# A change to a kernel

A Trainium2 kernel in raw Bass. Each change is traced through the code before it is run; then its result is given, and at the end why.

## The inputs

From the reference program:

~~~python
D_MODEL = 1024
BATCH = 1
SEQ = 256
DEPTH = 2
MEM_LEN = 256
EPS = 1e-6
Q_BLOCK = 128
A_HEADS = 8
A_QK_DIM = 64
A_V_DIM = 2 * A_QK_DIM
A_WIDTH = A_HEADS * A_V_DIM
B_WIDTH = D_MODEL // 2
CONV_W = 3
C_HEADS = 12
C_DIM = 128
C_WIDTH = C_HEADS * C_DIM
X_HEADS = 4
X_DIM = 128
X_WIDTH = X_HEADS * X_DIM
EVEN_MIX = A_WIDTH + B_WIDTH + X_WIDTH
ODD_MIX = C_WIDTH + X_WIDTH
EVEN_IN = 4 * A_WIDTH + 4 * B_WIDTH + 2 * X_WIDTH
ODD_IN = 4 * C_WIDTH + C_HEADS + 2 * X_WIDTH
DEPTH_2 = 1
GRID_W = 64
CTX_LEN = 256
HEAD_DIM = 64
ATTN_HEADS = 8
ATTN_KV_HEADS = 2
GQA_GROUP = ATTN_HEADS // ATTN_KV_HEADS
RET_HEADS = 8
ATTN_WIDTH = ATTN_HEADS * HEAD_DIM
KV_WIDTH = ATTN_KV_HEADS * HEAD_DIM
RET_WIDTH = RET_HEADS * HEAD_DIM
MIX_WIDTH = ATTN_WIDTH + RET_WIDTH
IN_PROJ_WIDTH = ATTN_WIDTH + 2 * KV_WIDTH + 4 * RET_WIDTH
FFN_HIDDEN = -(-8 * D_MODEL // (3 * 256)) * 256
N_MOD = 6
QBLOCK = 128
RET_CHUNK = 128
ROPE_BASE = 10000.0
ATTN_SCALE = HEAD_DIM ** -0.5
def setup_inputs(seed=0):
    out = dict(first_inputs(seed))
    for name, value in second_inputs(seed + 1).items():
        if name != "x":
            out[name + "_2"] = value
    return out
def setup_inputs(seed=0):
    import zlib
    import numpy as np
    out = dict(_drawn_inputs(seed))
    spreads = {}
    factors = {'e_norm_g': 3.112,
     'e_a_q_norm_g': 8.0,
     'e_a_k_norm_g': 8.0,
     'e_a_out_norm_g': 7.789,
     'e_b_conv_b': 8.0,
     'e_x_q_norm_g': 8.0,
     'e_x_k_norm_g': 8.0,
     'e_mem_norm_g': 8.0,
     'o_norm_g': 8.0,
     'o_c_q_norm_g': 8.0,
     'o_c_k_norm_g': 8.0,
     'o_x_q_norm_g': 8.0,
     'o_x_k_norm_g': 8.0,
     'o_mem_norm_g': 8.0,
     'g_post_mix_2': 200.0,
     'g_pre_ffn_2': 86.31,
     'g_post_ffn_2': 190.879,
     'q_norm_g_2': 64.0,
     'k_norm_g_2': 64.0,
     'ctx_2': 3.382,
     'c_ctx_2': 3.86,
     'b_mod_2': 8.0,
     'g_pre_mix_2': 8.0,
     'ret_decay_fwd_2': 8.0,
     'ret_decay_bwd_2': 8.0}
    for name, (base, spread) in spreads.items():
        noise = np.random.default_rng([zlib.crc32(name.encode()), seed]).standard_normal(out[name].shape)
        drawn = base * np.exp(spread * noise) if base else spread * noise
        out[name] = __import__('jax').numpy.asarray(drawn.astype(out[name].dtype))
    for name, factor in factors.items():
        out[name] = (out[name] * factor).astype(out[name].dtype)
    return out
~~~

## The kernel

This version passes the check below. Parts that the changes do not touch are left out, as marked.

~~~python
import math
from contextlib import ExitStack
import numpy as np
import concourse.bass as bass
from concourse import mybir
F32 = mybir.dt.float32
F32R = mybir.dt.float32r
ACT = mybir.ActivationFunctionType
ALU = mybir.AluOpType
AX = mybir.AxisListType
P = 128
D = 1024
T = 256
NT = T // P
KT = D // P
CW = 512
SUBK = 2
RAWK = 4
RAW_SLOTS, SPLIT_SLOTS, LEAD = 3, 4, 3
# ... lines 20 to 22 left out
EVEN_Y, ODD_Y, MIX_Y = 2048, 2048, 1024
BIG = -1e30
ROW = dict(e_norm=0, e_mem=8, o_norm=16, o_mem=24, pre_mix=32, pre_ffn=40, b_mod=48, c=96, c_ctx=104,
           conv_w=112, conv_b=124)
ROW2 = dict(aq=0, ak=1, aon=2, exq=3, exk=4, cq=5, ck=6, oxq=7, oxk=8)
CONST = {}
# ... lines 29 to 31 left out
    parts = {
        "ident": np.eye(P, dtype=np.float32),
        "tri": (p <= t).astype(np.float32),
        "dist": np.concatenate([np.where(p >= t[:, :P], p - t[:, :P], 1e34),
                                np.where(p + P >= t, p + P - t, 1e34)], axis=1).astype(np.float32),
    }
    pos = np.arange(T).reshape(NT, P).T.astype(np.float32)
    parts["expo"] = np.concatenate([pos + 1, T - pos, T - 1 - pos, pos], axis=1)
    at, out = 0, []
# ... lines 41 to 44 left out
    first = np.concatenate(out, axis=1)
    j = np.arange(T).reshape(NT, P).T[:, :, None]
    i = np.arange(T)[None, None, :]
    ret = np.concatenate([np.maximum(i - j, 0).reshape(P, -1), np.maximum(j - i, 0).reshape(P, -1),
                          (0.125 * (1 + (i == j))).reshape(P, -1)], axis=1).astype(np.float32)
    tok = np.arange(T)
# ... lines 51 to 56 left out
    return first, ret, np.ascontiguousarray(np.concatenate([cc, ss], axis=1))
class Step:
    def __init__(self, kind, panel=None, sub=None, h=None, src=None, dst=None, waits=(), xn=None, ready=None,
# ... lines 60 to 62 left out
                 v_evac=None, g=None, rope_done=None, qfb=None, prev_o=None, qkT_sb=None, m_ready=None,
                 am_ready=None, ret_sb=None, gate_ready=None):
        self.kind, self.on, self.free = kind, {}, {}
        self.panel, self.sub, self.h, self.src, self.dst, self.waits = panel, sub, h, src, dst, waits
        self.xn, self.ready, self.key, self.scale, self.bias, self.half = xn, ready, key, scale, bias, half
        self.tile, self.gs, self.c, self.h_evac, self.gate = tile, gs, c, h_evac, gate
        self.gate_tile, self.tiles, self.prev_s, self.part = gate_tile, tiles, prev_s, part
        self.what, self.after, self.rows, self.chunk, self.u, self.ctx = what, after, rows, chunk, u, ctx
        self.prev, self.mod_read, self.bias_done, self.which, self.mod_sb = prev, mod_read, bias_done, which, mod_sb
        self.v_evac, self.g, self.rope_done, self.qfb, self.prev_o = v_evac, g, rope_done, qfb, prev_o
        self.qkT_sb, self.m_ready, self.am_ready, self.ret_sb = qkT_sb, m_ready, am_ready, ret_sb
        self.gate_ready = gate_ready
class Panel:
# ... lines 76 to 84 stand in the diff
class Head:
    def __init__(self, type, g, j, tile, ready, gain=None, rows=None, part=0, base=0, kT_sb=None):
        self.type, self.g, self.j, self.tile, self.ready = type, g, j, tile, ready
        self.gain, self.rows, self.part, self.base, self.kT_sb = gain, rows, part, base, kT_sb
class Plan:
    def __init__(self):
        self.steps = []
        self.count = {}
        self.subs = []
        self.busy = {}
        self.acc_uses = 0
        self.src = {}
        self.tile_ready = {}
# ... lines 98 to 103 stand in the diff
            st.on[n] = self.count[n]
    def step(self, kind, **kw):
        st = Step(kind, **kw)
        self.steps.append(st)
        return st
    def uses(self, st, bank, by):
        st.free[bank] = self.busy.get(bank)
        self.busy[bank] = (by, st.on[by])
    def next_acc(self, st, by):
        st.acc = self.acc_uses % 2
# ... lines 114 to 120 stand in the diff
                 "gate": ("tanh_ready", "gate_ready"), "conv_h": ("v_evac",), "conv_c": ("conv_u",),
                 "conv_b": ("v_evac",), "conv_z": ("tanh_ready", "gate_ready"),
# ... lines 123 to 126 left out
                 "mix": ("v_evac",), "ffa": ("tanh_ready", "gate_ready"), "ffb": ("ytmp_ready", "yhi_ready", "y_ready")}
        frees = {"norm": "qk_evac", "copy": "v_evac", "gate": "gate_ready", "conv_h": "v_evac", "conv_c": "conv_u",
# ... lines 129 to 164 stand in the diff
        while self.later:
            p = min(self.later)
            for make in self.later.pop(p):
                make()
    def norm_rows(self, src, dst, *waits):
        st = self.step("rows_norm", src=src, dst=dst, waits=waits)
        self.tick(st, "sq_ready", "ms_ready", "rstd_ready", "rows_ready")
        self.uses(st, "scr", "sq_ready")
        return st
    def transposed(self, xn, ready, key, scale, bias=None):
        for half in range(2):
            st = self.step("rows_T", xn=xn, ready=ready, key=key, scale=scale, bias=bias, half=half)
            self.tick(st, "rt_ps", "rt_hi", "rt_lo")
            if bias is not None:
                self.tick(st, "rt_tmp")
                self.uses(st, "scr", "rt_lo")
            self.next_acc(st, "rt_tmp" if bias is not None else "rt_lo")
        self.src[key] = ("rt_lo", st.on["rt_lo"])
# ... lines 183 to 197 stand in the diff
            by = "s_rd" if kind in "AC" else "exp_ready"
            banks = {"A": ("s0", "s1"), "G": ("s0", "s1")}.get(kind, (f"s{h.n % 2}",))
            h.banks = banks
            for b in banks:
                self.uses(h.f2, b, by)
        def f3(part=0):
            st = self.step("PT", h=h, part=part)
            st.p_ready = h.f2.on["p_ready"]
            st.prev_o = self.count.get("o_ps", 0)
            self.tick(st, "PT_ps", "PT_sb")
# ... lines 208 to 213 stand in the diff
            if kind == "A":
                self.tick(h.f4, "sq_ready", "ms_ready", "rstd_ready", "on_ready")
                self.uses(h.f4, "o", "on_ready")
                self.uses(h.f4, "scr", "sq_ready")
            elif kind == "G":
                self.tick(h.f4, "yhi_ready", "y_ready")
                self.uses(h.f4, "o", "y_ready")
# ... lines 221 to 333 stand in the diff
            s = pl.step("forget_rows", g=g, prev=pl.count.get("s_rd", 0))
# ... lines 335 to 389 stand in the diff
    st.v_evac = pl.count["v_evac"]
    if stop == 3:
        pl.step("store")
        return finish(pl)
    pl.load("post_ffn", after=pl.count["o_ps"])
# ... lines 395 to 410 stand in the diff
    pl.tick(st, "sq_ready", "ms_ready", "rstd_ready", "post_done")
    pl.uses(st, "scr", "sq_ready")
# ... lines 413 to 445 stand in the diff
    made = 0
# ... lines 447 to 451 left out
    for st in pl.steps:
# ... lines 453 to 462 left out
    for st in out:
        if st.kind == "split":
            sub = st.sub
            if sub.k0 % RAWK == 0:
                nk = min(RAWK, sub.panel.kts - sub.k0)
# ... lines 468 to 476 left out
    pl.steps, pl.raws = out, raws
# ... lines 478 to 487 left out
def program(nc, w, out, stop=None):
    first_c, ret_c, rope_c = constants()
    pl = make_plan(stop)
    ctx = ExitStack()
    with ctx:
# ... lines 493 to 506 left out
        g2 = sb("g2", [P, 3072])
        zhi = sb("zhi", [P, 6, T], F32R, at=g2_at)
        zlo = sb("zlo", [P, 6, T], F32R, at=g2_at + 6 * T * 4)
        g0, g1 = sb("g0", [P, 3072]), sb("g1", [P, 3072])
        gates = sb("gates", [P, 16, T])
# ... lines 512 to 514 left out
        qkT = sb("qkT", [P, 2, T])
        ytmp = sb("ytmp", [P, T])
        scr = sb("scr", [P, 1024])
# ... lines 518 to 527 left out
        gain = {n: sb("gain_" + n, [P, 1]) for n in ("A", "ex", "C", "ox", "aon")}
# ... lines 529 to 549 left out
        ident = const("ident")
# ... lines 551 to 559 left out
        qfb = g2[:, 0:2048].rearrange("p (t h f d) -> p t h f d", t=NT, h=8, f=2)
# ... lines 561 to 567 left out
        ret = g0[:, 0:1024].rearrange("p (t n) -> p t n", t=NT)
# ... lines 569 to 572 left out
        acc = ctx.enter_context(nc.psum_tensor("acc", [P, 4, CW], F32))
        spsum = ctx.enter_context(nc.psum_tensor("spsum", [P, 2, CW], F32))
# ... lines 575 to 580 stand in the diff
            return acc[:, 2 * a:2 * a + 2, :].rearrange("p b (c t) -> p (b c) t", t=T)[:, 0:n, :]
# ... lines 582 to 587 left out
        def y_part(k0, n, lo, p0=0, p1=P):
# ... lines 589 to 601 left out
        def _(sp):
# ... lines 603 to 627 left out
            for r in pl.raws:
# ... lines 629 to 631 left out
                src = w[r.w][r.row:r.row + r.nk * P, r.col:r.col + r.ncols].rearrange("(k p) n -> p k n", p=P)
# ... lines 633 to 642 left out
        def _(pe):
            mm, tr = nc.tensor.matmul, nc.tensor.transpose
            def wait(pair):
                if pair:
                    pe.wait_ge(S[pair[0]], pair[1])
            def sub(st):
                s, pan = st.sub, st.sub.panel
                for pair in s.waits:
# ... lines 651 to 654 left out
                if pan.orient == "tok":
                    for t in range(NT):
# ... lines 657 to 663 stand in the diff
                            last = mm(o, lo, whi[:, slot, k, 0:pan.ncols], start=False, stop=z)
                else:
                    for c in range(pan.ncols // P):
# ... lines 667 to 673 stand in the diff
                            last = mm(o, wh, lo, start=False, stop=z, skip_group_check=True)
                last.then_inc(S["sub_done"], 1)
            def setup(st):
                pe.wait_ge(S["loaded_first"], n_first)
                tr(tp[:, 0:P], rows1, ident)
                mm(tp[:, P:P + 16], rows2, ident[0:16, 0:16], is_transpose=True).then_inc(S["cols_ps"], 1)
            def rows_T(st):
                wait(st.free["acc"])
                pe.wait_ge(S["rows_ready"], st.ready)
# ... lines 683 to 687 left out
                last.then_inc(S["rt_ps"], 1)
# ... lines 689 to 787 left out
            def ctx_state(st):
                pe.wait_ge(S["kfb_ready"], st.on["kfb_ready"])
                wait(st.free["o"])
                v = grp("g2", 1).rearrange("p (t n) -> p t n", t=NT)
                for h in range(8):
                    for t in range(NT):
                        last = mm(opsum[:, h * 64:(h + 1) * 64], kfb[:, t, h, :, :], v[:, t, h * 64:(h + 1) * 64],
                                  start=t == 0, stop=t == NT - 1)
                last.then_inc(S["state_ps"], 1)
# ... lines 797 to 803 left out
            def ret_T(st):
# ... lines 805 to 807 left out
                for i in (0, 1):
                    src = grp("g1", i).rearrange("p (t n) -> p t n", t=NT)
                    for t in range(NT):
                        last = tr(tp[:, i * T + t * P:i * T + (t + 1) * P], src[:, t, st.h * 64:st.h * 64 + P], ident)
                last.then_inc(S["qkT_ps"], 1)
            def ret_T2(st):
                wait(st.free["tp"])
                pe.wait_ge(S["qfb_ready"], st.qfb)
# ... lines 816 to 818 left out
                last.then_inc(S["qkT_ps"], 1)
            def ret_scores(st):
                pe.wait_ge(S["qkT_sb"], st.qkT_sb)
                wait(st.free[f"s{st.h % 2}"])
                p0 = (st.h % 2) * 64
                for j in range(NT):
                    last = mm(spsum[:, st.h % 2, j * T:(j + 1) * T], qkT[p0:p0 + 64, 1, j * P:(j + 1) * P],
                              qkT[p0:p0 + 64, 0, :], start=True, stop=True)
                last.then_inc(S["s_ps"], 1)
            def ret_pv(st):
                pe.wait_ge(S["am_ready"], st.am_ready)
                wait(st.free["o"])
                v = grp("g1", 2).rearrange("p (t n) -> p t n", t=NT)[:, :, st.h * 64:(st.h + 1) * 64]
                for i in range(NT):
                    o = opsum[:, i * 64:(i + 1) * 64]
                    for j in range(NT):
                        mm(o, am[:, st.h % 2, j * T + i * P:j * T + (i + 1) * P], v[:, j, :], start=j == 0, stop=False)
                    last = mm(o, qfbT[:, st.h % 2, i * P:(i + 1) * P], sfb[:, st.h, :], start=False, stop=True)
# ... lines 837 to 846 stand in the diff
                    "gqa_kT": gqa_kT, "ret_T": ret_T, "ret_T2": ret_T2, "ret_scores": ret_scores, "ret_pv": ret_pv,
# ... lines 848 to 855 left out
            def wait(pair):
                if pair and pair[1] > 0:
                    act.wait_ge(S[pair[0]], pair[1])
# ... lines 859 to 979 left out
                    nc.scalar.copy(yhi[b:b + 64, h.tile, :], opsum[b:b + 64, 0:T]).then_inc(S["yhi_ready"], 1)
                else:
                    wait(("ytmp_ready", st.on["ytmp_ready"]))
                    nc.scalar.copy(yhi[:, h.tile, :], ytmp[:, :]).then_inc(S["yhi_ready"], 1)
            def oT(st):
                wait(("ytmp_ready", st.on["ytmp_ready"]))
                nc.scalar.copy(yhi[:, st.h.tile, :], ytmp[:, :]).then_inc(S["yhi_ready"], 1)
# ... lines 987 to 992 left out
            def ctx_state(st):
                wait(("state_ps", 1))
                nc.scalar.mul(sfb, opsum[:, :].rearrange("p (h d) -> p h d", h=8), 0.125).then_inc(S["state_sb"], 1)
# ... lines 996 to 1014 left out
            def ret_decay(st):
                wait(("m_arg", st.on["m_arg"]))
                f(dmat[:, st.h % 2, :], dmat[:, st.h % 2, :], ACT.Exp).then_inc(S["m_exp"], 1)
# ... lines 1018 to 1021 left out
            def ret_norm(st):
                wait(("ret_mid", 1))
                before_squares(st)
                f(scr[:, :], g0[:, 0:1024], ACT.Square).then_inc(S["sq_ready"], 1)
                wait(("ytmp_ready", st.on["ytmp_ready"]))
                nc.scalar.copy(yhi[:, 4:8, :], scr[:, :].rearrange("p (k t) -> p k t", t=T))\
                    .then_inc(S["yhi_ready"], 1)
# ... lines 1029 to 1052 left out
        def _(dve):
            tt, ts, stt = nc.vector.tensor_tensor, nc.vector.tensor_scalar, nc.vector.scalar_tensor_tensor
            chain = [0]
            def wait(pair):
                if pair and pair[1] > 0:
                    dve.wait_ge(S[pair[0]], pair[1])
# ... lines 1059 to 1174 left out
            def scores(st):
# ... lines 1176 to 1212 left out
                else:
                    parts = [p2[:, 0, :], p2[:, 1, :]]
# ... lines 1215 to 1221 left out
            def to_lo(st, tile):
                wait(("yhi_ready", st.on["yhi_ready"]))
                tt(ylo[:, tile, :], ytmp[:, :], yhi[:, tile, :].bitcast(F32), ALU.subtract).then_inc(S["y_ready"], 1)
            def pv(st):
                h = st.h
                if h.type == "A":
                    wait(("sq_ready", st.on["sq_ready"]))
# ... lines 1229 to 1233 left out
                elif h.type == "G":
                    wait(("yhi_ready", st.on["yhi_ready"]))
                    b = h.base
                    tt(ylo[b:b + 64, h.tile, :], opsum[b:b + 64, 0:T], yhi[b:b + 64, h.tile, :].bitcast(F32),
# ... lines 1238 to 1248 stand in the diff
            def mod(st):
                raw_wait(dve, st.raw)
                if st.u == 0:
                    wait(("cum_out", 16))
                for k in range(RAWK):
                    for v in range(2 if st.ctx else 1):
                        c = scol[:, 8 * v + RAWK * st.u + k:8 * v + RAWK * st.u + k + 1]
                        src = raw[:, st.raw.i % RAW_SLOTS, k, :]
                        if st.u == 0 and k == 0:
                            ins = ts(macc[:, v, :], src, c, None, ALU.mult)
                        else:
                            ins = stt(macc[:, v, :], src, c, macc[:, v, :], ALU.mult, ALU.add)
                        if k == RAWK - 1 and v == (1 if st.ctx else 0):
                            ins.then_inc(S["mod_read"], 1)
                            wait(("mod_read", st.on["mod_read"]))
                        elif v == (1 if st.ctx else 0):
                            link(ins)
            def mod_bias(st):
                wait(("bias_in", 16 * st.on["bias_in"]))
                tt(macc[0:1, 0, :], macc[0:1, 0, :], macc[0:1, 1, :], ALU.add).then_inc(S["bias_done"], 1)
            def mod_out(st):
# ... lines 1270 to 1360 left out
            def decayed(dst, src, e, done):
# ... lines 1362 to 1365 left out
                last.then_inc(S[done], 1)
            def ctx_state(st):
                wait(("dec_exp", 1))
                wait(("v_evac", st.v_evac))
                decayed(kfb, grp("g2", 0), 2, "kfb_ready")
            def ret_q(st):
                wait(("state_ps", 1))
                wait(("rope_done", st.rope_done))
                decayed(qfb, grp("g1", 0), 0, "qfb_ready")
            def ret_decay(st):
# ... lines 1376 to 1381 stand in the diff
                wait(("s_ps", st.on["s_ps"]))
                wait(("m_ready", st.m_ready))
                wait(("o_ps", st.prev_o))
                tt(am[:, st.h % 2, :], spsum[:, st.h % 2, :], dmat[:, st.h % 2, :], ALU.mult)\
                    .then_inc(S["am_ready"], 1)
            def ret_norm(st):
                r = heads_of(g0[:, 0:1024], 16, 64)
                mean = stat(st, 0)[:, 0:16]
                wait(("ret_sb", st.ret_sb))
                link(nc.vector.tensor_reduce(mean, r, AX.X, ALU.add))
                link(ts(mean, mean, 1.0 / 64, None, ALU.mult))
                tt(r, r, across(mean, [P, 16, 64]), ALU.subtract).then_inc(S["ret_mid"], 1)
                wait(("sq_ready", st.on["sq_ready"]))
                link(nc.vector.tensor_reduce(stat(st, 0)[:, 0:16], heads_of(scr[:, :], 16, 64), AX.X, ALU.add))
                mean_rstd(st, 16, 64)
                tt(r, r, across(stat(st, 2)[:, 0:16], [P, 16, 64]), ALU.mult).then_inc(S["rn_ready"], 1)
# ... lines 1398 to 1404 stand in the diff
                wait(("sq_ready", st.on["sq_ready"]))
                mean_rstd(st, NT, D)
                wait(("mod_sb", st.mod_sb))
# ... lines 1408 to 1412 left out
            def evac_ffb(st):
                dve.wait_ge(S["sub_done"], st.done)
                wait(st.free["scr"])
                n = len(st.tiles)
                z = scr[:, 0:n * T].rearrange("p (k t) -> p k t", t=T)
                wait(("gate_ready", st.gate))
# ... lines 1419 to 1423 left out
            does = {"setup": setup, "split": split, "rows_norm": rows_norm, "rows_T": rows_T, "evac_norm": evac_norm,
# ... lines 1425 to 1436 left out
        def _(pool):
            def wait(pair):
                if pair and pair[1] > 0:
                    pool.wait_ge(S[pair[0]], pair[1])
# ... lines 1441 to 1461 left out
            def load(st):
                wait(("o_ps", st.after))
                wait(("rt_ps", st.rows))
# ... lines 1465 to 1467 left out
                elif st.what == "ctx":
                    pool.dma_start(rows_of["g2"], w["ctx_2"].rearrange("b (t p) d -> p (b t) d", p=P)).then_inc(s, 16)
                elif st.what == "rope":
                    pool.dma_start(g2[:, 2048:2304], w["const_rope"]).then_inc(s, 16)
# ... lines 1472 to 1475 left out
                else:
# ... lines 1477 to 1483 stand in the diff
            def ret_decay(st):
                wait(("m_exp", st.on["m_exp"]))
                m = dmat[:, st.h % 2, :]
# ... lines 1487 to 1493 stand in the diff
                    does[st.kind](st)
# ... lines 1495 to 1513 left out
    named.update(const_first=first_c, const_ret=ret_c, const_rope=rope_c)
# ... lines 1515 to 1523 left out
~~~

## The check

Each version is built for the chip and then run in the instruction-level simulator with its race detector on. The run must end, and the outputs must be finite and agree with the reference within bounds. A version can fail by a data race, a semaphore race, a deadlock, NaN or inf, wrong values, a read of memory that it has not written, or a refusal by the build. The simulator fills memory that was never written with NaN and refuses most reads of bytes that still belong to an earlier tile.

## Change 1, to the kernel above

~~~diff
--- before.py
+++ after.py
@@ -76,9 +76,9 @@
     def __init__(self, w, col, ncols, src, orient, kts):
         self.w, self.col, self.ncols, self.src, self.orient, self.kts = w, col, ncols, src, orient, kts
 class Sub:
-    def __init__(self, i, panel, k0, nk, waits):
+    def __init__(self, i, panel, k0, nk, first, last, waits):
         self.i, self.panel, self.k0, self.nk, self.waits = i, panel, k0, nk, waits
-        self.last = k0 + nk >= panel.kts
+        self.first, self.last = first, last
 class Load:
     def __init__(self, i, w, row, nk, col, ncols, read):
         self.i, self.w, self.row, self.nk, self.col, self.ncols, self.read = i, w, row, nk, col, ncols, read
@@ -98,6 +98,9 @@
         self.later = {}
         self.pos = 0
         self.heads = 0
+        self.gated = {}
+        self.chunks = []
+        self.pending = {}
     def tick(self, st, *names):
         for n in names:
             self.count[n] = self.count.get(n, 0) + 1
@@ -114,7 +117,7 @@
         st.free["acc"] = self.busy.get(("acc", st.acc))
         self.busy[("acc", st.acc)] = (by, st.on[by])
         self.acc_uses += 1
-    def panel(self, w, col, ncols, src, evac, orient="tok", kts=KT, **kw):
+    def panel(self, w, col, ncols, src, evac, orient="tok", kts=KT, opened=False, order=None, **kw):
         pan = Panel(w, col, ncols, src, orient, kts)
         ev = Step("evac_" + evac, panel=pan, **kw)
         ticks = {"norm": ("sq_ready", "ms_ready", "rstd_ready", "qk_evac"), "copy": ("v_evac",),
@@ -129,36 +132,50 @@
                  "conv_b": "v_evac", "conv_z": "gate_ready", "resid": "resid_done", "forget": "forget_in",
                  "rope": "rope_done", "normrope": "norm_mid", "ctxkv": "v_evac", "latkv": "v_evac",
                  "mix": "v_evac", "ffa": "gate_ready", "ffb": "ytmp_ready"}
+        pan.ev, pan.ticks, pan.frees = ev, ticks[evac], frees[evac]
         pan.acc = self.acc_uses % 2
         pan.free_acc = self.busy.get(("acc", pan.acc))
         self.acc_uses += 1
-        for k0 in range(0, kts, SUBK):
-            nk = min(SUBK, kts - k0)
+        pan.done = 0
+        if not opened:
+            for a, b in order or [(0, kts)]:
+                self.parts(pan, a, b)
+        return ev
+    def parts(self, pan, first, end):
+        for k0 in range(first, end, SUBK):
+            nk = min(SUBK, end - k0)
+            first = pan.done == 0
+            pan.done += nk
             waits = []
-            if k0 == 0:
+            if first:
                 waits += [pan.free_acc] if pan.free_acc else []
-                waits += [self.src[src]] if src in self.src else []
-            if src == "y":
+                waits += [self.src[pan.src]] if pan.src in self.src else []
+            if pan.src == "y":
                 waits.append(("y_ready", max(self.tile_ready[k] for k in range(k0, k0 + nk))))
-            sub = Sub(len(self.subs), pan, k0, nk, waits)
+            sub = Sub(len(self.subs), pan, k0, nk, first, pan.done == pan.kts, waits)
             self.subs.append(sub)
             self.steps.append(Step("sub", sub=sub))
             if sub.last:
+                ev = pan.ev
                 ev.done, ev.acc = len(self.subs), pan.acc
-                self.tick(ev, *ticks[evac])
-                self.busy[("acc", pan.acc)] = (frees[evac], ev.on[frees[evac]])
-                scr_by = {"norm": "ms_ready", "rope": "rope_done", "normrope": "rope_done", "ctxkv": "rope_done",
-                          "latkv": "rope_done", "ffb": "y_ready"}.get(evac)
+                self.tick(ev, *pan.ticks)
+                self.busy[("acc", pan.acc)] = (pan.frees, ev.on[pan.frees])
+                scr_by = {"evac_norm": "ms_ready", "evac_rope": "rope_done", "evac_normrope": "rope_done",
+                          "evac_ctxkv": "rope_done", "evac_latkv": "rope_done", "evac_ffb": "y_ready"}.get(ev.kind)
                 if scr_by:
                     self.uses(ev, "scr", scr_by)
                 self.steps.append(ev)
+                if ev.kind in ("evac_gate", "evac_conv_z"):
+                    for k in range(ev.tile, ev.tile + pan.ncols // P):
+                        self.gated[k] = ev.on["gate_ready"]
+                if ev.dst:
+                    assert not self.pending.get(ev.dst[0]), ev.dst
+                if ev.kind == "evac_ffb":
+                    for k in ev.tiles:
+                        self.tile_ready[k] = ev.on["y_ready"]
             for make in self.later.pop(self.pos, []):
                 make()
             self.pos += 1
-        if evac == "ffb":
-            for k in kw["tiles"]:
-                self.tile_ready[k] = ev.on["y_ready"]
-        return ev
     def at(self, pos, make):
         self.later.setdefault(max(pos, self.pos), []).append(make)
     def flush(self):
@@ -183,15 +200,16 @@
     def head(self, h, pos):
         h.n = self.heads
         self.heads += 1
+        self.pending[h.g] = self.pending.get(h.g, 0) + 1
         kind = h.type
         def f1():
             h.f1 = self.step("qkT", h=h, prev_s=self.count.get("s_ps", 0))
             self.tick(h.f1, "qkT_ps", "qkT_sb")
             self.uses(h.f1, "tp", "qkT_sb")
-        def f2():
+        def f2(transposes_due=0):
             h.f2 = self.step("scores", h=h)
             h.f2.qkT_sb = self.count["qkT_sb"]
-            h.f2.prev_pt = self.count.get("PT_ps", 0)
+            h.f2.prev_pt = self.count.get("PT_ps", 0) + transposes_due
             self.tick(h.f2, "s_ps", "mx_ready", "exp_ready", "p_ready")
             if kind in "AC":
                 self.tick(h.f2, "s_rd")
@@ -208,6 +226,7 @@
             self.uses(st, "tp", "PT_sb")
             h.f3 = st
         def f4():
+            self.pending[h.g] -= 1
             h.f4 = self.step("pv", h=h)
             h.f4.PT_sb = h.f3.on["PT_sb"]
             self.tick(h.f4, "o_ps")
@@ -221,113 +240,140 @@
                 self.tile_ready[h.tile] = h.f4.on["y_ready"]
             else:
                 self.tick(h.f4, "ytmp_ready", "yhi_ready", "y_ready")
+                h.f4.gate_ready = self.gated[h.tile]
                 self.uses(h.f4, "o", "ytmp_ready")
                 self.tile_ready[h.tile] = h.f4.on["y_ready"]
         def f5():
             h.f5 = self.step("oT", h=h)
             h.f5.on_ready = h.f4.on["on_ready"]
+            h.f5.gate_ready = self.gated[h.tile]
             self.tick(h.f5, "oT_ps", "ytmp_ready", "yhi_ready", "y_ready")
             self.uses(h.f5, "tp", "ytmp_ready")
             self.tile_ready[h.tile] = h.f5.on["y_ready"]
-        if kind != "G" or h.part == 0:
-            self.at(pos + 1, f1)
-        self.at(pos + 2, f2)
-        self.at(pos + 4, f3)
-        if kind == "G":
-            self.at(pos + 4, lambda: f3(1))
-        self.at(pos + 5, f4)
+        def due(at, make):
+            if pos is not None:
+                self.at(pos + at, make)
+        due(1, f1)
+        due(2, f2)
+        due(5 if kind == "A" else 4, f3)
+        due(6 if kind == "A" else 5, f4)
         if kind == "A":
-            self.at(pos + 7, f5)
-        return pos + 4
+            due(8, f5)
+        return f1, f2, f3, f4
+    def grouped(self, heads, pos):
+        fs = [self.head(h, None) for h in heads]
+        def beside(i):
+            if i > 0:
+                fs[i - 1][2](0)
+            if i < len(heads):
+                fs[i][1](i > 0)
+            if i > 0:
+                fs[i - 1][2](1)
+            if i + 1 < len(heads) and heads[i + 1].part == 0:
+                fs[i + 1][0]()
+            if i > 0:
+                fs[i - 1][3]()
+        self.at(pos, fs[0][0])
+        for i in range(len(heads) + 1):
+            self.at(pos + 1 + i, lambda i=i: beside(i))
+        return pos + 1 + len(heads)
     def residual(self):
         return [(n, self.count[n]) for n in ("resid_done", "post_done") if n in self.count]
     def load(self, what, after=0, rows=0):
         st = self.step("load", what=what, after=after, rows=rows)
         self.tick(st, "loaded_" + what)
         return st
-    def mod(self, chunk, ctx, gate):
-        prev = self.count.get("mod_ps", 0)
-        for u in range(KT // RAWK):
+    def mod(self, pos, chunk, ctx=False, gate=False):
+        pos = max(pos, self.pos) + max(pos, self.pos) % 2
+        def read(u):
+            if u == 0 and gate:
+                st = self.step("mod_bias_in", chunk=chunk, prev=self.count.get("mod_ps", 0))
+                self.tick(st, "bias_in")
             st = self.step("mod", chunk=chunk, u=u, ctx=ctx)
             self.tick(st, "mod_read")
-        if gate:
-            st = self.step("mod_bias", chunk=chunk, prev=prev)
-            self.tick(st, "bias_in", "bias_done")
-        st = self.step("mod_out", chunk=chunk, ctx=ctx, gate=gate, mod_read=self.count["mod_read"],
-                       bias_done=self.count.get("bias_done", 0))
-        self.tick(st, "mod_ps", "mod_sb")
-        self.uses(st, "tp", "mod_sb")
-        return st
+        def out():
+            if gate:
+                st = self.step("mod_bias", chunk=chunk)
+                st.on["bias_in"] = self.count["bias_in"]
+                self.tick(st, "bias_done")
+            st = self.step("mod_out", chunk=chunk, ctx=ctx, gate=gate, mod_read=self.count["mod_read"],
+                           bias_done=self.count.get("bias_done", 0))
+            self.tick(st, "mod_ps", "mod_sb")
+            self.uses(st, "tp", "mod_sb")
+            self.chunks.append(chunk)
+        self.at(pos, lambda: read(0))
+        self.at(pos + 2, lambda: read(1))
+        self.at(pos + 4, out)
+        return pos + 6
 def make_plan(stop=None):
     pl = Plan()
+    def heads(kind, g, evs, base, n, tile0, gap=4, **kw):
+        ready = [(s, e.on[s]) for e in evs for s in ("qk_evac", "v_evac") if s in e.on]
+        for j in range(n):
+            pl.head(Head(kind, g, j, tile0 + j, ready, **kw), base)
+            base += gap
+        return base
     pl.step("setup")
     st = pl.norm_rows("g0", "g0", ("loaded_g0", 16))
     pl.transposed("g0", st.on["rows_ready"], "x", ROW["e_norm"])
     stm = pl.norm_rows("h", "h", ("loaded_h", 16))
     pl.transposed("h", stm.on["rows_ready"], "side", ROW["e_mem"])
-    def heads(kind, g, evs, base, n, tile0, **kw):
-        ready = []
-        for e in evs:
-            for s in ("qk_evac", "v_evac", "rope_done"):
-                if s in e.on:
-                    ready.append((s, e.on[s]))
-        for j in range(n):
-            base = pl.head(Head(kind, g, j, tile0 + j, ready, **kw), base)
-        return base
     W = "e_w_in"
+    evs = [pl.panel(W, 0, CW, "x", "norm", gs=64, dst=("g0", 0)),
+           pl.panel(W, 1024, CW, "x", "norm", gs=64, dst=("g0", 1)),
+           pl.panel(W, 2048, CW, "x", "copy", dst=("g0", 2))]
+    b = heads("A", "g0", evs, pl.pos, 4, 0)
     pl.panel(W, 3072, CW, "x", "gate", "col", tile=0)
+    evs = [pl.panel(W, 512, CW, "x", "norm", gs=64, dst=("g1", 0)),
+           pl.panel(W, 1536, CW, "x", "norm", gs=64, dst=("g1", 1)),
+           pl.panel(W, 2560, CW, "x", "copy", dst=("g1", 2))]
+    b = heads("A", "g1", evs, max(b, pl.pos), 4, 4)
     pl.panel(W, 3584, CW, "x", "gate", "col", tile=4)
-    e0 = [pl.panel(W, 0, CW, "x", "norm", gs=64, dst=("g0", 0)),
-          pl.panel(W, 1024, CW, "x", "norm", gs=64, dst=("g0", 1)),
-          pl.panel(W, 2048, CW, "x", "copy", dst=("g0", 2))]
-    b = heads("A", "g0", e0, pl.pos, 4, 0)
-    e1 = [pl.panel(W, 512, CW, "x", "norm", gs=64, dst=("g1", 0)),
-          pl.panel(W, 1536, CW, "x", "norm", gs=64, dst=("g1", 1)),
-          pl.panel(W, 2560, CW, "x", "copy", dst=("g1", 2))]
+    evs = [pl.panel(W, 6144, CW, "x", "norm", gs=128, dst=("g0", 0)),
+           pl.panel("e_w_mem_kv", 0, CW, "side", "norm", gs=128, dst=("g0", 1)),
+           pl.panel("e_w_mem_kv", CW, CW, "side", "copy", dst=("g0", 2))]
+    b = heads("X", "g0", evs, max(b, pl.pos), 4, 12, gain="ex")
     pl.panel(W, 6656, CW, "x", "gate", "col", tile=12)
-    b = heads("A", "g1", e1, max(b, pl.pos), 4, 4)
     ch = pl.panel(W, 4096, CW, "x", "conv_h", "col")
     pl.panel(W, 4608, CW, "x", "conv_c", "col", h_evac=ch.on["v_evac"])
-    ex = [pl.panel(W, 6144, CW, "x", "norm", gs=128, dst=("g0", 0)),
-          pl.panel("e_w_mem_kv", 0, CW, "side", "norm", gs=128, dst=("g0", 1)),
-          pl.panel("e_w_mem_kv", CW, CW, "side", "copy", dst=("g0", 2))]
-    b = heads("X", "g0", ex, max(b, pl.pos), 4, 12, gain="ex")
-    pl.transposed("h", stm.on["rows_ready"], "side", ROW["o_mem"])
     pl.panel(W, 5120, CW, "x", "conv_b", "col")
     ev = pl.panel(W, 5632, CW, "x", "conv_z", "col", tile=8)
     st = pl.step("conv", gate=ev.on["gate_ready"], v_evac=pl.count["v_evac"])
     pl.tick(st, "ytmp_ready", "yhi_ready", "y_ready")
     for k in range(8, 12):
         pl.tile_ready[k] = st.on["y_ready"]
-    eo = [pl.panel("o_w_mem_kv", 0, CW, "side", "norm", gs=128, dst=("g1", 1)),
-          pl.panel("o_w_mem_kv", CW, CW, "side", "copy", dst=("g1", 2))]
-    pl.flush()
+    pl.transposed("h", stm.on["rows_ready"], "side", ROW["o_mem"])
     pl.load("x", rows=pl.count["rt_ps"])
     for c in range(2):
         pl.panel("e_w_out", c * CW, CW, "y", "resid", kts=EVEN_Y // P, c=c)
+    assert not pl.later
     if stop == 1:
         pl.step("store")
         return finish(pl)
     st = pl.norm_rows("h", "gates", *pl.residual())
+    evs = [pl.panel("o_w_mem_kv", CW, CW, "side", "copy", dst=("g1", 2))]
     pl.transposed("gates", st.on["rows_ready"], "x", ROW["o_norm"])
+    evs.append(pl.panel("o_w_mem_kv", 0, CW, "side", "norm", gs=128, dst=("g1", 1)))
+    pl.tile_ready = {}
     W = "o_w_in"
     pl.panel(W, 6144, 12, "x", "forget")
     st = pl.step("forget_sum")
     pl.tick(st, "logf_ready", "cum_ps", "cum_sb", "cum_sb2", "cum_out")
     pl.uses(st, "o", "cum_sb2")
-    eo.append(pl.panel(W, 6156, CW, "x", "norm", gs=128, dst=("g1", 0)))
+    evs.append(pl.panel(W, 6156, CW, "x", "norm", gs=128, dst=("g1", 0)))
+    b = heads("X", "g1", evs, pl.pos, 4, 12, gain="ox")
     pl.panel(W, 6668, CW, "x", "gate", "col", tile=12)
-    b = heads("X", "g1", eo, pl.pos, 4, 12, gain="ox")
-    mods = [(0, True, False), (1, True, False), (2, True, False), (3, True, False)]
+    m = pl.pos
+    for chunk in range(4):
+        m = pl.mod(m, chunk, ctx=True) + 2
     for g in range(3):
         buf = ("g2", "g0", "g1")[g]
-        pl.panel(W, 4608 + CW * g, CW, "x", "gate", "col", tile=4 * g)
-        if g >= 1:
-            pl.mod(*mods.pop(0))
         evs = [pl.panel(W, CW * g, CW, "x", "norm", gs=128, dst=(buf, 0)),
                pl.panel(W, 1536 + CW * g, CW, "x", "norm", gs=128, dst=(buf, 1))]
-        if g >= 1:
-            pl.mod(*mods.pop(0))
+        if g == 2:
+            assert not pl.pending["g2"]
+            pl.load("ctx", after=pl.count["o_ps"])
+            pl.load("rope", after=pl.count["o_ps"])
         evs.append(pl.panel(W, 3072 + CW * g, CW, "x", "copy", dst=(buf, 2)))
         masked = {}
         def make_rows(g=g, masked=masked):
@@ -335,55 +381,67 @@
             pl.tick(s, "rows_in", "mask0", "mask1")
             masked["mask1"] = s.on["mask1"]
         b = max(b, pl.pos)
-        pl.at(b, make_rows)
+        pl.at(b - 1, make_rows)
         b = heads("C", buf, evs, b, 4, 4 * g, rows=masked)
-    pl.load("ctx", after=pl.count["o_ps"])
-    st = pl.norm_rows("g2", "g2", ("loaded_ctx", 16))
+        if g == 2:
+            st = pl.norm_rows("g2", "g2", ("loaded_ctx", 16))
+            pl.step("rope_tables")
+        pl.panel(W, 4608 + CW * g, CW, "x", "gate", "col", tile=4 * g)
+    assert pl.chunks == [0, 1, 2, 3] and not pl.pending["g0"]
     pl.step("mod_cols", which="mix", mod_sb=pl.count["mod_sb"])
     pl.transposed("g2", st.on["rows_ready"], "side", "ctx_A", "ctx_B")
-    pl.load("rope", after=pl.count["o_ps"])
-    pl.step("rope_tables")
-    W = "w_in_2"
-    pl.panel(W, 512, 256, "side", "ctxkv")
-    pl.panel(W, 1280, CW, "side", "copy", dst=("g2", 0))
-    pl.panel(W, 1792, CW, "side", "copy", dst=("g2", 1))
-    pl.flush()
+    pl.load("post_mix", after=pl.count["o_ps"])
+    m = pl.pos
+    for chunk in range(4, 10):
+        m = pl.mod(m, chunk, gate=chunk < 6)
+    V = "w_in_2"
+    pl.panel(V, 512, 256, "side", "ctxkv")
+    pl.panel(V, 1280, CW, "side", "copy", dst=("g2", 0))
     for c in range(2):
-        pl.panel("o_w_out", c * CW, CW, "y", "resid", kts=ODD_Y // P, c=c)
+        pl.panel("o_w_out", c * CW, CW, "y", "resid", kts=ODD_Y // P, c=c, order=[(12, 16), (0, 12)])
+    assert not any(pl.pending.values())
     if stop == 2:
+        pl.flush()
         pl.step("store")
         return finish(pl)
     pl.load("ret", after=pl.count["o_ps"])
-    pl.load("post_mix", after=pl.count["o_ps"])
+    st = pl.norm_rows("h", "gates", *pl.residual())
     pl.step("decays")
-    st = pl.step("ctx_state")
-    pl.tick(st, "kfb_ready", "state_ps", "state_sb")
-    st.v_evac = pl.count["v_evac"]
-    pl.uses(st, "o", "state_sb")
-    st = pl.norm_rows("h", "gates", *pl.residual())
+    pl.panel(V, 1792, CW, "side", "copy", dst=("g2", 1))
+    v_evac = pl.count["v_evac"]
     pl.transposed("gates", st.on["rows_ready"], "x", "mix_A", "mix_B")
-    evs = [pl.panel(W, 512, 256, "x", "latkv"), pl.panel(W, 0, CW, "x", "normrope")]
-    st = pl.step("gqa_kT", ready=[("rope_done", evs[0].on["rope_done"])])
+    def ctx_state():
+        st = pl.step("ctx_state", v_evac=v_evac)
+        pl.tick(st, "kfb_ready", "state_ps", "state_sb")
+        pl.uses(st, "o", "state_sb")
+    pl.at(pl.pos + 1, ctx_state)
+    pl.tile_ready = {}
+    lat = pl.panel(V, 512, 256, "x", "latkv")
+    q = pl.panel(V, 0, CW, "x", "normrope")
+    st = pl.step("gqa_kT", ready=[("rope_done", lat.on["rope_done"])])
     pl.tick(st, "kT_ps", "kT_sb")
     pl.uses(st, "tp", "kT_sb")
-    kT_sb = st.on["kT_sb"]
-    b = pl.pos
-    ready = [("rope_done", evs[1].on["rope_done"]), ("v_evac", evs[0].on["v_evac"])]
+    ready = [("rope_done", q.on["rope_done"]), ("v_evac", lat.on["v_evac"])]
+    gqa = []
     for j in range(4):
         for part in range(2):
             hd = part * 4 + j
-            b = pl.head(Head("G", "g0", j, hd // 2, ready, part=part, base=(hd % 2) * 64, kT_sb=kT_sb), b)
-    rq = [pl.panel(W, 768, CW, "x", "rope", dst=("g1", 0)),
-          pl.panel(W, 1280, CW, "x", "rope", dst=("g1", 1)),
-          pl.panel(W, 1792, CW, "x", "copy", dst=("g1", 2))]
-    pl.panel(W, 2304, CW, "x", "gate", "col", tile=4)
-    for a in ((4, False, True), (5, False, True), (6, False, False), (7, False, False), (8, False, False),
-              (9, False, False)):
-        pl.mod(*a)
+            gqa.append(Head("G", "g0", j, hd // 2, ready, part=part, base=(hd % 2) * 64, kT_sb=st.on["kT_sb"]))
+    pl.grouped(gqa, pl.pos + 1)
+    rq = [pl.panel(V, 768, CW, "x", "rope", dst=("g1", 0)),
+          pl.panel(V, 1280, CW, "x", "rope", dst=("g1", 1)),
+          pl.panel(V, 1792, CW, "x", "copy", dst=("g1", 2))]
+    assert not pl.pending["g0"]
+    retention(pl, rq, pl.pos)
+    pl.panel(V, 2304, CW, "x", "gate", "col", tile=4)
+    outs = [pl.panel("w_out_2", c * CW, CW, "y", "mix", kts=MIX_Y // P, c=c, opened=True) for c in range(2)]
+    for o in outs:
+        pl.parts(o.panel, 0, 4)
     pl.flush()
-    retention(pl, rq)
-    for c in range(2):
-        pl.panel("w_out_2", c * CW, CW, "y", "mix", kts=MIX_Y // P, c=c)
+    for o in outs:
+        pl.parts(o.panel, 4, 8)
+    assert pl.chunks == list(range(10))
+    pl.tile_ready = {}
     st = pl.step("post", which=0, mod_sb=pl.count["mod_sb"])
     pl.tick(st, "sq_ready", "ms_ready", "rstd_ready", "post_done")
     pl.uses(st, "scr", "sq_ready")
@@ -395,16 +453,13 @@
     st = pl.norm_rows("h", "gates", *pl.residual())
     pl.step("mod_cols", which="ffn", mod_sb=pl.count["mod_sb"])
     pl.transposed("gates", st.on["rows_ready"], "x", "ffn_A", "ffn_B")
+    pl.mod(pl.mod(pl.pos + 8, 10, gate=True), 11, gate=True)
     for j in range(0, FFN, CW):
         n = min(CW, FFN - j)
         slot = (j // CW) % 2
         a = pl.panel("w_ffn_in", j, n, "x", "ffa", "col", tile=4 * slot)
         pl.panel("w_ffn_in", FFN + j, n, "x", "ffb", "col", gate_tile=4 * slot, gate=a.on["gate_ready"],
                  tiles=list(range(j // P, (j + n) // P)))
-        if j == CW:
-            pl.mod(10, False, True)
-        if j == 2 * CW:
-            pl.mod(11, False, True)
     for c in range(2):
         pl.panel("w_ffn_out", c * CW, CW, "y", "mix", kts=FFN // P, c=c)
     st = pl.step("post", which=1, mod_sb=pl.count["mod_sb"])
@@ -413,33 +468,55 @@
     st.v_evac = pl.count["v_evac"]
     pl.step("store")
     return finish(pl)
-def retention(pl, rq):
-    st = pl.step("ret_q", rope_done=pl.count["rope_done"])
-    pl.tick(st, "qfb_ready")
+def retention(pl, rq, pos):
     ready = [("rope_done", rq[1].on["rope_done"]), ("v_evac", rq[2].on["v_evac"])]
-    for h in range(8):
-        m = pl.step("ret_decay", h=h)
-        pl.tick(m, "m_arg", "m_exp", "m_ready")
-        if h % 2 == 0:
-            a = pl.step("ret_T", h=h, prev_s=pl.count["s_ps"], ready=ready, qfb=st.on["qfb_ready"])
+    qfb = {}
+    decay, score, out = {}, {}, {}
+    def ret_q():
+        st = pl.step("ret_q", rope_done=pl.count["rope_done"])
+        pl.tick(st, "qfb_ready")
+        qfb["ready"] = st.on["qfb_ready"]
+    def ret_decay(h):
+        st = decay[h] = pl.step("ret_decay", h=h)
+        st.am_read = score[h - 2].on["am_ready"] if h >= 2 else 0
+        pl.tick(st, "m_arg", "m_exp", "m_ready")
+    def beside(h):
+        if h < 8 and h % 2 == 0:
+            a = pl.step("ret_T", h=h, prev_s=pl.count["s_ps"], ready=ready)
             pl.tick(a, "qkT_ps", "qkT_sb")
             pl.uses(a, "tp", "qkT_sb")
-            a2 = pl.step("ret_T2", h=h, prev_o=pl.count["o_ps"], qfb=a.qfb)
-            pl.tick(a2, "qkT_ps", "qkT_sb")
-            pl.uses(a2, "tp", "qkT_sb")
-        s = pl.step("ret_scores", h=h, prev_o=pl.count["o_ps"] - (h >= 2), qkT_sb=pl.count["qkT_sb"], m_ready=m.on["m_ready"])
-        pl.tick(s, "s_ps", "am_ready")
-        pl.uses(s, f"s{h % 2}", "am_ready")
-        o = pl.step("ret_pv", h=h, am_ready=s.on["am_ready"])
-        pl.tick(o, "o_ps", "ret_sb")
-        pl.uses(o, "o", "ret_sb")
-    st = pl.step("ret_norm", ret_sb=pl.count["ret_sb"], gate_ready=pl.count["gate_ready"])
-    pl.tick(st, "ret_mid", "sq_ready", "ms_ready", "rstd_ready", "rn_ready", "rt_ps", "ytmp_ready", "yhi_ready",
-            "y_ready")
-    pl.next_acc(st, "ytmp_ready")
-    pl.uses(st, "scr", "y_ready")
-    for k in range(4, 8):
-        pl.tile_ready[k] = st.on["y_ready"]
+            qkT_sb = a.on["qkT_sb"]
+            qfb["qkT"] = qkT_sb
+        if h > 0:
+            o = out[h - 1] = pl.step("ret_pv", h=h - 1, am_ready=score[h - 1].on["am_ready"])
+            pl.tick(o, "o_ps", "ret_sb")
+            pl.uses(o, "o", "ret_sb")
+        if h < 8 and h % 2 == 0:
+            a = pl.step("ret_T2", h=h, prev_o=pl.count["o_ps"], qfb=qfb["ready"])
+            pl.tick(a, "qkT_ps", "qkT_sb")
+            pl.uses(a, "tp", "qkT_sb")
+        if h < 8:
+            prev_o = out[h - 2].on["o_ps"] if h >= 2 else pl.count["o_ps"]
+            s = score[h] = pl.step("ret_scores", h=h, prev_o=prev_o, qkT_sb=qfb["qkT"], m_ready=decay[h].on["m_ready"])
+            pl.tick(s, "s_ps", "am_ready")
+            pl.uses(s, f"s{h % 2}", "am_ready")
+        if h + 2 < 8:
+            ret_decay(h + 2)
+    def ret_norm():
+        st = pl.step("ret_norm", ret_sb=pl.count["ret_sb"], gate_ready=pl.count["gate_ready"])
+        pl.tick(st, "ret_mid", "sq_ready", "ms_ready", "rstd_ready", "rn_ready", "rt_ps", "ytmp_ready", "yhi_ready",
+                "y_ready")
+        pl.uses(st, "s0", "ytmp_ready")
+        pl.uses(st, "s1", "ytmp_ready")
+        pl.uses(st, "scr", "y_ready")
+        for k in range(4, 8):
+            pl.tile_ready[k] = st.on["y_ready"]
+    ret_decay(0)
+    ret_decay(1)
+    ret_q()
+    for h in range(9):
+        pl.at(pos + h, lambda h=h: beside(h))
+    pl.at(pos + 9, ret_norm)
 def finish(pl):
     out = []
     n = len(pl.subs)
@@ -575,6 +652,7 @@
         tp = ctx.enter_context(nc.psum_tensor("tp", [P, CW], F32))
         opsum = ctx.enter_context(nc.psum_tensor("opsum", [P, CW], F32))
         S = {n: ctx.enter_context(nc.semaphore(n)) for n in SEMS}
+        spt = spsum[:, :, :].rearrange("p b (c t) -> p (b c) t", t=T)
         def acc2(a, n=CW):
             return acc[:, 2 * a:2 * a + 2, 0:n]
         def acct(a, n=4):
@@ -657,7 +735,7 @@
                         o = acc[:, 2 * pan.acc + t, 0:pan.ncols]
                         for k in range(s.nk):
                             hi, lo = operand(pan.src, s.k0 + k)
-                            a, z = s.k0 + k == 0, s.k0 + k == pan.kts - 1
+                            a, z = s.first and k == 0, s.last and k == s.nk - 1
                             hi, lo = hi[:, t * P:(t + 1) * P], lo[:, t * P:(t + 1) * P]
                             mm(o, hi, whi[:, slot, k, 0:pan.ncols], start=a, stop=False)
                             mm(o, hi, wlo[:, slot, k, 0:pan.ncols], start=False, stop=False)
@@ -667,7 +745,7 @@
                         o = acct(pan.acc)[:, c, :]
                         for k in range(s.nk):
                             hi, lo = operand(pan.src, s.k0 + k)
-                            a, z = s.k0 + k == 0 and c % 2 == 0, s.k0 + k == pan.kts - 1
+                            a, z = s.first and k == 0 and c % 2 == 0, s.last and k == s.nk - 1
                             wh, wl = (t[:, slot, k, c * P:(c + 1) * P] for t in (whi, wlo))
                             mm(o, wh, hi, start=a, stop=False, skip_group_check=True)
                             mm(o, wl, hi, start=False, stop=False, skip_group_check=True)
@@ -837,10 +915,11 @@
                 last.then_inc(S["o_ps"], 1)
             def ret_norm(st):
                 pe.wait_ge(S["rn_ready"], st.on["rn_ready"])
-                wait(st.free["acc"])
+                wait(st.free["s0"])
+                wait(st.free["s1"])
                 for k in range(4):
                     for t in range(NT):
-                        last = tr(acct(st.acc)[:, k, t * P:(t + 1) * P], ret[:, t, k * P:(k + 1) * P], ident)
+                        last = tr(spt[:, k, t * P:(t + 1) * P], ret[:, t, k * P:(k + 1) * P], ident)
                 last.then_inc(S["rt_ps"], 1)
             does = {"sub": sub, "setup": setup, "rows_T": rows_T, "qkT": qkT_, "scores": scores, "PT": PT, "pv": pv,
                     "oT": oT, "mod_out": mod_out, "forget_sum": forget_sum, "ctx_state": ctx_state,
@@ -1238,11 +1317,15 @@
                        ALU.subtract).then_inc(S["y_ready"], 1)
                 else:
                     wait(("o_ps", st.on["o_ps"]))
+                    wait(("y_ready", st.on["y_ready"] - 1))
+                    wait(("gate_ready", st.gate_ready))
                     stt(ytmp[:, :], opsum[:, 0:T], 0.5, gates[:, h.tile, :], ALU.mult, ALU.mult)\
                         .then_inc(S["ytmp_ready"], 1)
                     to_lo(st, h.tile)
             def oT(st):
                 wait(("oT_ps", st.on["oT_ps"]))
+                wait(("y_ready", st.on["y_ready"] - 1))
+                wait(("gate_ready", st.gate_ready))
                 stt(ytmp[:, :], tp[:, 0:T], gain["aon"][:, :], gates[:, st.h.tile, :], ALU.mult, ALU.mult)\
                     .then_inc(S["ytmp_ready"], 1)
                 to_lo(st, st.h.tile)
@@ -1376,6 +1459,7 @@
                 h = st.h
                 dve.wait_ge(S["loaded_ret"], 16)
                 m = dmat[:, h % 2, :]
+                wait(("am_ready", st.am_read))
                 link(ts(m, rett[:, 1, :], lg[:, 8 + h:9 + h], None, ALU.mult))
                 stt(m, rett[:, 0, :], lg[:, h:h + 1], m, ALU.mult, ALU.add).then_inc(S["m_arg"], 1)
             def ret_scores(st):
@@ -1398,7 +1482,7 @@
                 wait(("rt_ps", st.on["rt_ps"]))
                 z = scr[:, :].rearrange("p (k t) -> p k t", t=T)
                 wait(("gate_ready", st.gate_ready))
-                stt(z, acct(st.acc), 0.5, gates[:, 4:8, :], ALU.mult, ALU.mult).then_inc(S["ytmp_ready"], 1)
+                stt(z, spt, 0.5, gates[:, 4:8, :], ALU.mult, ALU.mult).then_inc(S["ytmp_ready"], 1)
                 wait(("yhi_ready", st.on["yhi_ready"]))
                 tt(ylo[:, 4:8, :], z, yhi[:, 4:8, :].bitcast(F32), ALU.subtract).then_inc(S["y_ready"], 1)
             def post(st):
@@ -1477,7 +1561,7 @@
                     i = st.what == "post_ffn"
                     pool.dma_start(post_gain[i], w["g_post_ffn_2" if i else "g_post_mix_2"].to_broadcast([P, D]))\
                         .then_inc(s, 16)
-            def mod_bias(st):
+            def mod_bias_in(st):
                 wait(("mod_ps", st.prev))
                 pool.dma_start(macc[0:1, 1, :], w["b_mod_2"][:, st.chunk * CW:(st.chunk + 1) * CW])\
                     .then_inc(S["bias_in"], 16)
@@ -1487,7 +1571,7 @@
                 nc.gpsimd.tensor_tensor(m, m, rett[:, 2, :], ALU.mult).then_inc(S["m_ready"], 1)
             nc.gpsimd.memset(half_neg[:, :], -0.5).then_inc(S["setup_pool"], 1)
             pool.wait_ge(S["setup_pool"], 1)
-            does = {"forget_sum": forget_sum, "forget_rows": forget_rows, "load": load, "mod_bias": mod_bias,
+            does = {"forget_sum": forget_sum, "forget_rows": forget_rows, "load": load, "mod_bias_in": mod_bias_in,
                     "ret_decay": ret_decay}
             for st in pl.steps:
                 if st.kind in does:
~~~

### Trace

1. Hunks in order.
- `Sub`: first/last are passed in. `Plan`: `gated`, `chunks` and `pending` are added.
- `panel`/`parts`: K may be walked out of order or in two visits; evac ticks move to the last sub.
- `head`/`grouped`: A transposes come one position later, G heads are pipelined by hand, and `gate_ready` waits are added.
- `mod`: spread over positions, with `mod_bias_in` split off for the pool.
- `make_plan`: panels are reordered, loads of ctx, rope and post_mix move up, and the two mix panels stay open together.
- `retention`: software pipeline `beside(h)`; `ret_norm` moves from acc to spsum (`spt`).
- PE: start/stop come from sub.first/last. DVE: added waits on `y_ready`, `gate_ready` and `am_ready`.

2. `parts`. `first = pan.done == 0` reassigns the argument inside the loop, but `range(first, end, SUBK)` is already built. For `order=[(12, 16), (0, 12)]`, k0=12 is first and k0=10 brings done to 16, so it is last. start=True falls on k=12 only and stop on k=11. The later matmuls without the clearing flag accumulate, as the Trainium skill's PSUM page describes. In the column form only even c starts; chunks c and c+1 share a 2 KiB bank, so the odd one overwrites where bits are clear. Sound.

3. Open mix panels. They take acc 0 and acc 1 (in some order), and each `free_acc` is the last evacuation of that acc. No `next_acc` falls between the two visits, because `ret_norm` now uses s0/s1. `spt` has 4 chunks of 256 fp32, exactly two banks. PE waits `free["s0"]` and `free["s1"]`, which are am_ready of heads 6 and 7. DVE reads only one PSUM input. Legal.

4. Positions in the even layer. Heads g0 start at 12, 16, 20, 24; the last pv is at 30, before the evac into g0 at 35. Heads g1 start at 28 to 40, with the last pv at 46 and the last oT at 48. X heads start at 44 to 56, with the last pv at 61, before e_w_out at 64. Gate tile 0 is evacuated at 15, before the first oT at 20, so `self.gated[h.tile]` exists.

5. Odd layer. With b the start of the last C group, pv falls at b+5, b+9, b+13, b+17. Subs are: gate b..b+3, ctxkv to b+7, copy to b+11, tiles 12–15 at b+12 and b+13, and tiles 0–11 at b+14..b+19. Tiles 8,9 are at b+18 and 10,11 at b+19. The step at b+17 is already emitted, so `tile_ready` is defined. It is tight but closed.

6. mod. Reads are at p and p+2 and out at p+4, with p even. Chunks 0–3 need 32 positions of 48. Chunks 4–9 need 36 positions: gate 4, ctxkv 4, copy 4, out 16, copy 4, latkv 4 already give 40. `mod_bias_in` waits `mod_ps` of the previous chunk before it overwrites row 1 of macc; `mod_bias` waits `16 * st.on["bias_in"]`. The non-ctx mod writes only v=0, so the DMA meets no DVE write.

7. grouped G heads. Could `prev_pt = count + 1` deadlock? PE order is PT(i-1,0), scores(i), PT(i-1,1), qkT(i+1), pv(i-1). PT part 1 needs tp free, which is PT_sb of part 0, placed before scores(i) in every engine's list. PE scores feeds s_ps and then PE proceeds to PT part 1, which raises the awaited PT_ps. The cycle does not close if `prev_pt` is consumed off PE; those lines are left out. The eight heads finish at pos+10, inside the 12 rq subs.

8. retention, h=0. Emitted: ret_decay(0), ret_decay(1), ret_q; then after sub pos: ret_T(0), ret_T2(0), ret_scores(0), ret_decay(2); after sub pos+1: ret_pv(0), ret_scores(1), ret_decay(3). dmat slot 0 for decay(2) is guarded by `wait(("am_ready", st.am_read))`, with the am_ready of scores(0). The am slots are guarded by prev_o = o_ps of h-2. Overwriting qkT for h=2 uses prev_s, which includes scores(1). Overwriting qfbT comes after pv(1), through `prev_o=pl.count["o_ps"]`. The write-after-read side holds.

9. Read-after-write of qfbT. Before, `qkT_sb=pl.count["qkT_sb"]` was taken after both ret_T and ret_T2 had ticked, so the PE wait in ret_scores covered both copies out of tp, and ret_pv came later on PE. Now `qkT_sb = a.on["qkT_sb"]` is read from the ret_T step, and `qfb["qkT"]` keeps it. If the count before is n, scores(0) waits n+1 while the qfbT copy raises n+2.

10. Who else orders `mm(o, qfbT[:, st.h % 2, ...], sfb[:, st.h, :])`? ret_pv waits only am_ready and `free["o"]`. The free is the ret_sb of the preceding head, or for h=0 an older reader of o; neither follows ret_T2(h). am_ready comes from DVE after s_ps(h), m_ready(h) and prev_o. s_ps(h) proves only n+1. m_ready(h) descends from the exp of ret_decay(h), which was emitted before ret_T2(h). No tp user stands between ret_T2(0) and ret_pv(0) on PE; odd heads are covered by the next ret_T's wait on tp, except 7, where the copy is older and pv(6), pv(7) have no new tp wait.

11. Does the sub between them help? Its split is emitted about LEAD=3 subs earlier, before ret_T2, and the gate panel's acc wait was taken at sub pos. It gives no order.

12. The remaining question is which engine copies tp into qfbT. If DVE does, am_ready follows that copy in its in-order queue and the hole closes. Those lines are left out. The printed DVE functions run ret_q, ret_decay, ret_scores, ret_norm without a gap for ret_T or ret_T2, while ACT has a left-out stretch of 19 lines between ctx_state and ret_decay. That layout favours ACT but does not prove it. On ACT, nothing orders the write of qfbT with PE's read for h = 0, 2, 4, 6.

13. Early loads. ctx and rope go into g2 after all g2 heads (`assert not pl.pending["g2"]`) with an o_ps wait. post_mix is loaded while heads in g1 are pending; where post_gain lives is left out.

14. Weighing. Planning, accumulation and slots hold where printed. The one wait that lost coverage is qkT_sb of ret_T2, with a possible rescue only if DVE makes that copy. The forecast is a data race on qfbT between the copy and ret_pv, found by the race detector even if timing is kind; a pass remains possible.

Verdict before the run: it fails with a data race (chance of passing: 42 in 100).

### Result

The version failed with a data race.

~~~text
RaceCondition: Single-core race (core 0)
READ(gates_63) without proper synchronization with prior op WRITE(gates_63) which is Activation instruction #544, but this READ is only synchronized with Activation instructions through #543.
Prior Instruction I-8033 : ACT TensorCopy wait:S[o_ps]>=36 out=[dt.float32@gates_63_set+2048:[[4096, 128], [1, 512]]] in=[dt.float32@tp_set:[[512, 128], [1, 512]]]  update:S[qkT_sb]++1
[cut]
~~~

## Trying a fix

Steps 9, 10 and 12 found it: write #544, the ACT copy from `tp` raising `qkT_sb` after `o_ps>=36` (28 earlier heads plus 8 G heads), is likely `ret_T2(0)`'s; the read is likely `ret_pv(0)`'s. `ret_pv` itself must wait that later count, leaving `ret_scores` early.

~~~diff
--- before.py
+++ after.py
@@ -489,5 +489,5 @@
             qfb["qkT"] = qkT_sb
         if h > 0:
-            o = out[h - 1] = pl.step("ret_pv", h=h - 1, am_ready=score[h - 1].on["am_ready"])
+            o = out[h - 1] = pl.step("ret_pv", h=h - 1, am_ready=score[h - 1].on["am_ready"], qkT_sb=qfb["qfbT"])
             pl.tick(o, "o_ps", "ret_sb")
             pl.uses(o, "o", "ret_sb")
@@ -495,4 +495,5 @@
             a = pl.step("ret_T2", h=h, prev_o=pl.count["o_ps"], qfb=qfb["ready"])
             pl.tick(a, "qkT_ps", "qkT_sb")
+            qfb["qfbT"] = a.on["qkT_sb"]
             pl.uses(a, "tp", "qkT_sb")
         if h < 8:
@@ -905,4 +906,5 @@
                 last.then_inc(S["s_ps"], 1)
             def ret_pv(st):
+                pe.wait_ge(S["qkT_sb"], st.qkT_sb)
                 pe.wait_ge(S["am_ready"], st.am_ready)
                 wait(st.free["o"])
~~~

Each `ret_pv` now waits for its own pair's `ret_T2` count: `beside` emits `ret_pv(h-1)` before it records the next pair's value. The copy needs only `o_ps` of earlier heads, so no cycle closes. A later `ret_T` increment follows the counted ones on ACT, so the wait stays free of a semaphore race. The remaining risk is a second fault further on, in `ret_norm`, the two open mix panels or the spread `mod` chunks, whose code is partly left out. Chance of passing: 80 in 100.

The patched version passed the check.

The run confirms the missing wait; it was not on a chip. The reader and `ret_T2`'s left-out ACT body were guesses. The patch cures: each `ret_pv` awaits its own pair's copy. Only the overlap of that copy with `ret_pv` goes. The forecast's "needs only `o_ps`" is false: the copy also needs TensorE's transposes, which wait `free["tp"]` and `qfb_ready`. They precede `ret_pv` on TensorE, so no cycle closes.

## Why change 1 failed

A read on another engine than its writer's has to be ordered after that write, by its own wait, by an earlier wait on its engine or through other engines. Before the change `ret_scores` took `qkT_sb=pl.count["qkT_sb"]` after both transposes had ticked, and `ret_pv` followed it on TensorE, so one wait protected qkT and qfbT.

The code decides which wait is missing. The Trainium skill's overview page says engines run in parallel and synchronise only through semaphores, so a chip could read stale qfbT (not run).

The trace in hindsight. The forecast was right, by the right cause: steps 9 and 10 decided it. The result settles step 12's guess about left-out lines: the copy is on ACT.

Step 1's "evac ticks move to the last sub" is false: the old code already ticked the evacuation under `if sub.last:`; what moves there is the `tile_ready` of `ffb`.

Step 6 is false: "already give 40". Those six terms sum to 36, and the gate panel comes before `m = pl.pos`, which leaves 32. With the normrope panel it is 36, and the last out is due at 34, so the conclusion stands.

Step 12's "h = 0, 2, 4, 6" drops head 7, which step 10 had found without a new tp wait. Whether `free["o"]`, ret_sb of head 6, covers it depends on that tick's engine, which is left out.

Step 7's prev_pt and step 13's post_gain rested on left-out lines. The patched version keeps both.

To carry over. When a wait value taken from a running count is replaced by one step's own tick, list every buffer whose write the old count covered, and check that each reader, here `ret_pv` on qfbT, is still ordered after that write.
